# Pairing the adaLN weight chunks beside the main weight stream (sync and tensor queues), and prefetching the S5 quarter inputs on the gpsimd queue

A Trainium2 kernel in raw Bass, reviewed for correctness before it was run.

## The reference

~~~python
import math
import jax, jax.numpy as jnp
from jax import lax
import numpy as np
D_MODEL = 2048
BATCH = 1
SEQ = 128
DEPTH = 2
DEC_BATCH = 1
DEC_SEQ = 128
PAST_LEN = 128
GRID_W = 64
N_MIXERS = 2
N_HEADS = 16
HEAD_DIM = D_MODEL // N_HEADS
NA_ROWS_MAX = 8
NA_COLS = 16
RPB_R = 2 * NA_ROWS_MAX - 1
RPB_C = 2 * NA_COLS - 1
S5_CH = 16
S5_GROUPS = D_MODEL // S5_CH
S5_P = 64
Q_BLOCK = 128
EPS = 1e-6
DT_MIN = 0.001
DT_MAX = 0.1
kernel_name = "hybrid_na_s5_prefix_denoise_step"
def _rmsnorm(x, g):
    xf = x.astype(jnp.float32)
    y = xf * lax.rsqrt(jnp.mean(xf * xf, axis=-1, keepdims=True) + EPS)
    return (y * g.astype(jnp.float32)).astype(x.dtype)
def _pre(x, cond, g, w_ada, b_ada):
    shift, scale, gate = jnp.split(jax.nn.silu(cond) @ w_ada + b_ada, 3, axis=-1)
    h = _rmsnorm(x, g) * (1 + scale) + shift
    return h, gate
def _na_proj(h, w_in):
    b, l, _ = h.shape
    q, k, v, z = jnp.split(h @ w_in, 4, axis=-1)
    shp = (b, l, N_HEADS, HEAD_DIM)
    return q.reshape(shp), k.reshape(shp), v.reshape(shp), z
def _ctx_attention(q, k, v):
    b, l, h, d = q.shape
    nblk = l // Q_BLOCK
    qb = jnp.moveaxis(q.reshape(b, nblk, Q_BLOCK, h, d), 1, 0)
    scale = HEAD_DIM ** -0.5
    def blk(qi):
        s = jnp.einsum("bqhd,bkhd->bhqk", qi, k).astype(jnp.float32) * scale
        p = jax.nn.softmax(s, axis=-1).astype(v.dtype)
        return jnp.einsum("bhqk,bkhd->bqhd", p, v)
    o = lax.map(blk, qb)
    return jnp.moveaxis(o, 0, 1).reshape(b, l, h, d)
def _latent_na(q, k, v, k_ctx, v_ctx, rpb):
    b, n, h, d = q.shape
    rows = n // GRID_W
    kr = min(NA_ROWS_MAX, rows)
    qg = q.reshape(b, rows, GRID_W, h, d)
    kg = k.reshape(b, rows, GRID_W, h, d)
    vg = v.reshape(b, rows, GRID_W, h, d)
    col = jnp.arange(GRID_W)
    c0 = jnp.clip(col - NA_COLS // 2, 0, GRID_W - NA_COLS)
    col_ok = (col[None, :] >= c0[:, None]) & (col[None, :] < c0[:, None] + NA_COLS)
    dc_idx = jnp.clip(col[None, :] - col[:, None] + NA_COLS - 1, 0, RPB_C - 1)
    scale = HEAD_DIM ** -0.5
    neg = jnp.float32(-1e30)
    def row_block(r):
        r0 = jnp.clip(r - kr // 2, 0, rows - kr)
        qr = lax.dynamic_index_in_dim(qg, r, axis=1, keepdims=False)
        kw = lax.dynamic_slice_in_dim(kg, r0, kr, axis=1)
        vw = lax.dynamic_slice_in_dim(vg, r0, kr, axis=1)
        dr_idx = r0 + jnp.arange(kr) - r + NA_ROWS_MAX - 1
        bias = rpb[:, dr_idx[:, None, None], dc_idx[None, :, :]]
        bias = jnp.transpose(bias, (0, 2, 1, 3)).astype(jnp.float32)
        s_loc = jnp.einsum("bqhd,bikhd->bhqik", qr, kw).astype(jnp.float32) * scale + bias[None]
        s_loc = jnp.where(col_ok[None, None, :, None, :], s_loc, neg)
        s_ctx = jnp.einsum("bqhd,bjhd->bhqj", qr, k_ctx).astype(jnp.float32) * scale
        s = jnp.concatenate([s_loc.reshape(b, h, GRID_W, kr * GRID_W), s_ctx], axis=-1)
        p = jax.nn.softmax(s, axis=-1).astype(v.dtype)
        p_loc = p[..., : kr * GRID_W].reshape(b, h, GRID_W, kr, GRID_W)
        p_ctx = p[..., kr * GRID_W:]
        return (jnp.einsum("bhqik,bikhd->bqhd", p_loc, vw)
                + jnp.einsum("bhqj,bjhd->bqhd", p_ctx, v_ctx))
    o = lax.map(row_block, jnp.arange(rows))
    return jnp.moveaxis(o, 0, 1).reshape(b, n, h, d)
def _na_out(x, o, z, gate, w_out):
    b, l = x.shape[:2]
    out = (o.reshape(b, l, D_MODEL) * jax.nn.silu(z)) @ w_out
    return x + gate * out
def _na_layer_ctx(x, c_ctx, p):
    g, w_ada, b_ada, w_in, rpb, w_out = p
    h, gate = _pre(x, c_ctx, g, w_ada, b_ada)
    q, k, v, z = _na_proj(h, w_in)
    o = _ctx_attention(q, k, v)
    return _na_out(x, o, z, gate, w_out), k, v
def _na_layer_lat(x, cond, k_ctx, v_ctx, p):
    g, w_ada, b_ada, w_in, rpb, w_out = p
    h, gate = _pre(x, cond, g, w_ada, b_ada)
    q, k, v, z = _na_proj(h, w_in)
    o = _latent_na(q, k, v, k_ctx, v_ctx, rpb)
    return _na_out(x, o, z, gate, w_out)
def _s5_discretise(a_re, a_im, log_dt, b_re, b_im):
    a_re = a_re.astype(jnp.float32)
    a_im = a_im.astype(jnp.float32)
    b_re = b_re.astype(jnp.float32)
    b_im = b_im.astype(jnp.float32)
    dt = jnp.exp(log_dt.astype(jnp.float32))[:, None]
    mag = jnp.exp(a_re * dt)
    ab_re = mag * jnp.cos(a_im * dt)
    ab_im = mag * jnp.sin(a_im * dt)
    den = a_re * a_re + a_im * a_im
    nr = ab_re - 1.0
    f_re = (nr * a_re + ab_im * a_im) / den
    f_im = (ab_im * a_re - nr * a_im) / den
    bb_re = f_re[..., None] * b_re - f_im[..., None] * b_im
    bb_im = f_re[..., None] * b_im + f_im[..., None] * b_re
    return ab_re, ab_im, bb_re, bb_im
def _complex_combine(e1, e2):
    a1r, a1i, b1r, b1i = e1
    a2r, a2i, b2r, b2i = e2
    return (a2r * a1r - a2i * a1i, a2r * a1i + a2i * a1r,
            a2r * b1r - a2i * b1i + b2r, a2r * b1i + a2i * b1r + b2i)
def _s5_scan(ug, a_re, a_im, log_dt, b_re, b_im, h0):
    ab_re, ab_im, bb_re, bb_im = _s5_discretise(a_re, a_im, log_dt, b_re, b_im)
    bu_re = jnp.einsum("blgc,gpc->blgp", ug, bb_re)
    bu_im = jnp.einsum("blgc,gpc->blgp", ug, bb_im)
    if h0 is not None:
        h0r, h0i = h0
        bu_re = bu_re.at[:, 0].add(ab_re * h0r - ab_im * h0i)
        bu_im = bu_im.at[:, 0].add(ab_re * h0i + ab_im * h0r)
    ar = jnp.broadcast_to(ab_re, bu_re.shape)
    ai = jnp.broadcast_to(ab_im, bu_re.shape)
    _, _, hr, hi = lax.associative_scan(_complex_combine, (ar, ai, bu_re, bu_im), axis=1)
    return hr, hi
def _s5_readout(hr, hi, c_re, c_im):
    return (jnp.einsum("blgp,gcp->blgc", hr, c_re.astype(jnp.float32))
            - jnp.einsum("blgp,gcp->blgc", hi, c_im.astype(jnp.float32)))
def _s5_layer(x, cond, p, init, return_state):
    (g, w_ada, b_ada, w_in, a_re, a_im, log_dt, b_re, b_im, c_re, c_im,
     d_skip, w_glu, b_glu, w_out) = p
    bsz, l, _ = x.shape
    h, gate = _pre(x, cond, g, w_ada, b_ada)
    u, z = jnp.split(h @ w_in, 2, axis=-1)
    uf = u.astype(jnp.float32)
    ug = uf.reshape(bsz, l, S5_GROUPS, S5_CH)
    if init is None:
        h0f, h0b = None, None
    else:
        st = init.astype(jnp.float32)
        h0f, h0b = (st[:, 0, 0], st[:, 0, 1]), (st[:, 1, 0], st[:, 1, 1])
    hfr, hfi = _s5_scan(ug, a_re[0], a_im[0], log_dt[0], b_re[0], b_im[0], h0f)
    hbr, hbi = _s5_scan(ug[:, ::-1], a_re[1], a_im[1], log_dt[1], b_re[1], b_im[1], h0b)
    y = _s5_readout(hfr, hfi, c_re[0], c_im[0]) + _s5_readout(hbr, hbi, c_re[1], c_im[1])[:, ::-1]
    y = y.reshape(bsz, l, D_MODEL) + d_skip.astype(jnp.float32) * uf
    y = jax.nn.gelu(y).astype(x.dtype)
    y = y * jax.nn.sigmoid(y @ w_glu + b_glu)
    out = (y * jax.nn.silu(z)) @ w_out
    x_new = x + gate * out
    if return_state:
        final = jnp.stack([jnp.stack([hfr[:, -1], hfi[:, -1]], axis=1),
                           jnp.stack([hbr[:, -1], hbi[:, -1]], axis=1)], axis=1)
        return x_new, final
    return x_new
def setup_inputs(seed: int = 0) -> dict:
    key = jax.random.key(seed)
    ks = jax.random.split(key, 32)
    f32 = jnp.float32
    d = D_MODEL
    sd = d ** -0.5
    def nrm(k, shape, s=1.0):
        return jax.random.normal(k, shape, f32) * s
    n_idx = jnp.arange(S5_P, dtype=f32)
    return {
        "x_prompt": nrm(ks[0], (BATCH, SEQ, d)),
        "x_sample": nrm(ks[1], (DEC_BATCH, DEC_SEQ, d)),
        "cache_l0_k": nrm(ks[2], (DEC_BATCH, PAST_LEN, N_HEADS, HEAD_DIM)),
        "cache_l0_v": nrm(ks[3], (DEC_BATCH, PAST_LEN, N_HEADS, HEAD_DIM)),
        "state_l1_s5": nrm(ks[4], (DEC_BATCH, 2, 2, S5_GROUPS, S5_P), 0.5),
        "c": nrm(ks[5], (DEC_BATCH, d)),
        "c_ctx": nrm(ks[6], (d,)),
        "l0_norm_g": 1.0 + nrm(ks[7], (d,), 0.1),
        "l0_w_ada": nrm(ks[8], (d, 3 * d), 0.5 * sd),
        "l0_b_ada": nrm(ks[9], (3 * d,), 0.01),
        "l0_w_in": nrm(ks[10], (d, 4 * d), sd),
        "l0_rpb": nrm(ks[11], (N_HEADS, RPB_R, RPB_C), 0.1),
        "l0_w_out": nrm(ks[12], (d, d), sd),
        "l1_norm_g": 1.0 + nrm(ks[13], (d,), 0.1),
        "l1_w_ada": nrm(ks[14], (d, 3 * d), 0.5 * sd),
        "l1_b_ada": nrm(ks[15], (3 * d,), 0.01),
        "l1_w_in": nrm(ks[16], (d, 2 * d), sd),
        "l1_a_re": -0.5 + nrm(ks[17], (2, S5_GROUPS, S5_P), 0.01),
        "l1_a_im": jnp.pi * n_idx + nrm(ks[18], (2, S5_GROUPS, S5_P), 0.01),
        "l1_log_dt": jax.random.uniform(ks[19], (2, S5_GROUPS), f32,
                                        minval=math.log(DT_MIN), maxval=math.log(DT_MAX)),
        "l1_b_re": nrm(ks[20], (2, S5_GROUPS, S5_P, S5_CH), (2.0 * S5_CH) ** -0.5),
        "l1_b_im": nrm(ks[21], (2, S5_GROUPS, S5_P, S5_CH), (2.0 * S5_CH) ** -0.5),
        "l1_c_re": nrm(ks[22], (2, S5_GROUPS, S5_CH, S5_P), (2.0 * S5_P) ** -0.5),
        "l1_c_im": nrm(ks[23], (2, S5_GROUPS, S5_CH, S5_P), (2.0 * S5_P) ** -0.5),
        "l1_d": nrm(ks[24], (d,)),
        "l1_w_glu": nrm(ks[25], (d, d), sd),
        "l1_b_glu": nrm(ks[26], (d,), 0.01),
        "l1_w_out": nrm(ks[27], (d, d), sd),
        "final_norm_g": 1.0 + nrm(ks[28], (d,), 0.1),
    }
def reference(x_prompt, x_sample, cache_l0_k, cache_l0_v, state_l1_s5, c, c_ctx,
              l0_norm_g, l0_w_ada, l0_b_ada, l0_w_in, l0_rpb, l0_w_out,
              l1_norm_g, l1_w_ada, l1_b_ada, l1_w_in, l1_a_re, l1_a_im, l1_log_dt,
              l1_b_re, l1_b_im, l1_c_re, l1_c_im, l1_d, l1_w_glu, l1_b_glu, l1_w_out,
              final_norm_g):
    params = [
        (l0_norm_g, l0_w_ada, l0_b_ada, l0_w_in, l0_rpb, l0_w_out),
        (l1_norm_g, l1_w_ada, l1_b_ada, l1_w_in, l1_a_re, l1_a_im, l1_log_dt,
         l1_b_re, l1_b_im, l1_c_re, l1_c_im, l1_d, l1_w_glu, l1_b_glu, l1_w_out),
    ]
    caches = [(cache_l0_k, cache_l0_v), (state_l1_s5,)]
    cond = c[:, None, :]
    yp, ys = x_prompt, x_sample
    new_state = []
    for i in range(DEPTH):
        if i % N_MIXERS == 0:
            yp, k_new, v_new = _na_layer_ctx(yp, c_ctx, params[i])
            ys = _na_layer_lat(ys, cond, caches[i][0], caches[i][1], params[i])
            new_state += [k_new, v_new]
        else:
            yp, st_new = _s5_layer(yp, c_ctx, params[i], None, True)
            ys = _s5_layer(ys, cond, params[i], caches[i][0], False)
            new_state.append(st_new)
    y_prompt = _rmsnorm(yp, final_norm_g)
    y_sample = _rmsnorm(ys, final_norm_g)
    new_k_l0, new_v_l0, new_state_l1 = new_state
    return (y_prompt, y_sample, new_k_l0, new_v_l0, new_state_l1)
_drawn_inputs = setup_inputs
def setup_inputs(seed=0):
    import zlib
    import numpy as np
    out = dict(_drawn_inputs(seed))
    spreads = {}
    factors = {'cache_l0_k': 2.937,
     'l0_b_ada': 4.257,
     'l0_rpb': 64.0,
     'l1_b_ada': 3.047,
     'l1_a_re': 20.615,
     'l1_b_glu': 64.0,
     'l1_c_re': 3.219,
     'l1_c_im': 3.234}
    for name, (base, spread) in spreads.items():
        noise = np.random.default_rng([zlib.crc32(name.encode()), seed]).standard_normal(out[name].shape)
        drawn = base * np.exp(spread * noise) if base else spread * noise
        out[name] = __import__('jax').numpy.asarray(drawn.astype(out[name].dtype))
    for name, factor in factors.items():
        out[name] = (out[name] * factor).astype(out[name].dtype)
    return out
~~~

## The kernel before

This version passed the check below.

Parts that the change does not touch are left out, as marked.

~~~python
import math
from contextlib import ExitStack
import concourse.bass as bass
from concourse import mybir
import numpy as np
F32 = mybir.dt.float32
F32R = mybir.dt.float32r
ALU = mybir.AluOpType
ACT = mybir.ActivationFunctionType
AX = mybir.AxisListType.X
P = 128
D = 2048
KT = D // P
NS = 2
BN = 512
CK = 4
NCK = KT // CK
NH = 16
HB = BN // P
EPS = 1e-6
QSCALE = float(P) ** -0.5
GRID_W, NA_COLS, NA_ROWS = 64, 16, 8
NEG = -1e30
S5G, S5P, S5C = 128, 64, 16
CH = 4
NCH = P // CH
M2 = NS * NCH
NW = 4
NR = 16
GW = 2 * NR
NDL = 2 * CH - 1
NQ = 4 * NW
GQ = 2 * NR // 4
B_IN0, B_OUT0, B_IN1, B_GLU, B_OUT1, B_END = 0, 16, 20, 28, 32, 36
A_EARLY = 8
UB = 2 * NCK
NU = B_END * UB
AHEAD = 3
TG = KT // 2
STAGES = (B_IN0, B_OUT0, B_IN1, B_GLU, B_OUT1)
def table_units(n):
    if n < 12:
        steps = ((1, 3, 4, 7, 8), (11, 14, 15, 17, 18), (18, 21, 22, 27, 28))[n % 3] if n else (4, 6, 7, 9, 10)
        return tuple(UB * 4 * (n // 3) + u for u in steps)
    steps = ((2, 5, 6, 8, 9), (9, 11, 12, 14, 15), (16, 18, 19, 21, 22), (23, 25, 26, 28, 29))[n - 12]
    return tuple(UB * B_OUT0 + u for u in steps)
ROUND = 1.5 * 2.0 ** 23
TWO_PI_HI = 6.28125
TWO_PI_LO = 2 * math.pi - TWO_PI_HI
def ada_beside(b):
    if 0 <= b < 12:
        return 8 + b
    if B_OUT0 <= b < B_OUT0 + 4:
        return 20 + b - B_OUT0
    return None
S5_BESIDE = (("u", 0, UB * 22 + 1, 2), ("S", 0, UB * 22 + 3, 9), ("u", 1, UB * 23 + 4, 2), ("S", 1, UB * 23 + 6, 9),
             ("u", 2, UB * 25 + 2, 2))
SCAN_FROM = (UB * 23 + 4, UB * 24 + 7)
SCAN_LAG = 20
def s5_beside(k):
    return next(((step, w, k - first) for step, w, first, n in S5_BESIDE if first <= k < first + n), (None, 0, 0))
def is_gate(a):
    return a % 12 >= 8
def fins(b):
    return sum(1 + is_gate(ada_beside(x)) for x in range(b) if ada_beside(x) is not None)
def fin_bank(b):
    return 4 if b == B_IN1 else 7
def ada_order(b):
    return sum(ada_beside(x) is not None for x in range(b))
def build(nc, d):
    with ExitStack() as ctx:
        K = 1024
        def at(name, shape, off, dt=F32):
            return nc.alloc_sbuf_tensor_at(name, shape, dt, offset=16512 + off)
        def sem(name):
            return ctx.enter_context(nc.semaphore(name))
        raw = at("raw", [P, 4, CK * BN], 0)
        whi = at("whi", [P, 4, 2, BN], 32 * K, F32R)
        wlo = at("wlo", [P, 4, 2, 2, BN], 0, F32R)
        araw = at("araw", [P, 2, CK * BN], 64 * K)
        xhi = at("xhi", [P, KT, NS, P], 80 * K, F32R)
        xlo = at("xlo", [P, KT, NS, P], 96 * K, F32R)
        X = at("X", [P, NS, D], 112 * K)
        gate = at("gate", [P, NS, D], 128 * K)
        WA = at("WA", [P, NS, D], 144 * K)
# ... lines 86 to 111 left out
        tmo = at("tmo", [P, 2, BN], ar + 8 * K)
        ce = at("ce", [P, 2, CH + 2, GQ, S5C], 48 * K)
        bt = at("bt", [P, 2, GQ, CH * S5C], 54 * K)
        m2 = at("m2", [P, GQ * CH * S5C], 58 * K)
        bbf = at("bbf", [P, 2, GQ, S5C], 60 * K)
        bbb = at("bbb", [P, 2, GQ, S5C], 61 * K)
        par = at("par", [P, 4, GQ, S5C], 62 * K)
        bs = at("bs", [P, 2, 4, P], m + 2 * K)
        apw = at("apw", [P, 2, CH + 1, S5G], ar + 20 * K + 256)
        ff = at("ff", [P, 2, S5G], ar + 25 * K + 256)
        bb = at("bb", [P, 2, GQ, S5C], ar + 26 * K + 256)
        bands = at("bands", [P, 4, 2, NDL, S5C], ar + 27 * K + 256)
        pw = at("pw", [P, 2, 2, CH, GQ], ar + 30 * K + 768)
        dm = at("dm", [P, 4, 2, S5C], ar + 31 * K + 256)
        tmp = at("tmp", [P, 18, S5G], 128 * K)
        btab2 = at("btab2", [P, NR, 2, P], 48 * K)
        btab3 = at("btab3", [P, NR, 2, P], 0)
        bth = at("bth", [P, 2, NR // 2, 2, P], 64 * K)
        ctab0 = at("ctab0", [P, 4, 2, CH, GQ, S5C], 32 * K)
        ctab1 = at("ctab1", [P, 4, 2, CH, GQ, S5C], 48 * K)
        kd = at("kd", [P, 2, NR, P], 16 * K)
        hy = at("hy", [P, 2, 2, 2 * GW, NCH], 80 * K)
# ... lines 134 to 147 left out
        Y = at("Y", [P, NS, D], 112 * K)
# ... lines 149 to 151 left out
        ps = ctx.enter_context(nc.psum_tensor("ps", [P, 8, BN], F32))
        band_d = nc.dram_tensor("band_scratch", (NW, 4, 4, 2, S5C, NDL * S5C), F32).ap()
        bt_d = nc.dram_tensor("btab_scratch", (NW, P, NR * 2 * P), F32).ap()
        ct_d = nc.dram_tensor("ctab_scratch", (NW, P, 4, 2 * CH * GQ * S5C), F32).ap()
        u_d = nc.dram_tensor("u_scratch", (NS * P, D), F32).ap()
        x_keep = nc.dram_tensor("x_keep", (P, NS * D), F32).ap()
        gate_keep = nc.dram_tensor("gate_keep", (P, NS * D), F32).ap()
        y_d = nc.dram_tensor("y_scratch", (NS * P, D), F32).ap()
        s_const, s_pole, s_par, s_x = sem("const_in"), sem("poles_in"), sem("params_in"), sem("x_in")
        s_raw = [sem(f"raw_in{i}") for i in range(4)]
        s_araw = [sem(f"araw_in{i}") for i in range(2)]
        s_hi, s_lo, s_wused = sem("w_hi"), sem("w_lo"), sem("w_used")
        s_ada0, s_ada1 = sem("ada_early_used"), sem("ada_used")
        s_cz, s_cond, s_adasb = sem("cond_zero"), sem("cond_ready"), sem("ada_sb")
        s_adaE, s_adaEout = sem("ada_early_fin"), sem("ada_early_out")
        s_adafin, s_adaout, s_bg = sem("ada_fin"), sem("ada_out"), sem("bgate_in")
# ... lines 168 to 172 left out
        s_bsout = [sem(f"b_stored{i}") for i in range(2)]
        s_ctm, s_ends, s_bbm = sem("c_table"), sem("c_ends"), sem("bb_ready")
        s_ctout, s_dm, s_f = sem("c_stored"), sem("skip_in"), sem("s5_factors")
        s_band, s_bandsb, s_bandd, s_bandout = sem("band_pe"), sem("band_sb"), sem("band_d"), sem("band_stored")
# ... lines 177 to 201 left out
        def wait_evacuated(eng, b):
# ... lines 203 to 206 left out
            elif b < B_GLU:
                eng.wait_ge(s_evA, NS * (B_OUT0 + b - B_IN1 + 1))
            else:
                eng.wait_ge(s_evV, NS * (B_IN1 - B_OUT0 + b - B_GLU + 1))
        def chain(eng, s):
            n = [0]
            def mark(ins):
                n[0] += 1
                ins.then_inc(s, 1)
                eng.wait_ge(s, n[0])
            return mark
        @block.sync
        def _(sp):
            for name, dst in (("condT", condT), ("ident", ident), ("perm", perm), ("selbc", selbc),
                              ("sel2", sel2), ("bT", bT), ("gT", gT)):
                sp.dma_start(dst[:], d[name]).then_inc(s_const, 16)
            for e in range(A_EARLY * NCK):
                if e >= 4:
                    sp.wait_ge(s_ada0, e - 3)
                sp.dma_start(raw[:, e % 4], d["wada"][e // NCK, :, e % NCK]).then_inc(s_raw[e % 4], 16)
            def half_b_table(n):
                if n == 0:
                    for half in range(2):
                        sp.wait_ge(s_bsout[half], 16 * NQ)
                    sp.wait_ge(s_ctout, 16 * NQ)
                    sp.wait_ge(s_bandout, 128 * NW)
                    sp.wait_ge(s_ada1, NCK * ada_order(B_END))
                if n >= 2:
                    sp.wait_ge(s_S, NR // 2 * (n - 1))
                half = NR // 2 * 2 * P
                sp.dma_start(bth[:, n % 2].rearrange("p r i c -> p (r i c)"),
                             bt_d[n // 2, :, n % 2 * half:(n % 2 + 1) * half]).then_inc(s_bth[n % 2], 16)
                if n == 3:
                    sp.dma_start(btab2[:].rearrange("p r i c -> p (r i c)"), bt_d[2]).then_inc(s_bt[0], 16)
            def load_tables():
                def y_tables(w):
                    sp.dma_start((ctab0, ctab1)[w % 2][:].rearrange("p q i t g c -> p q (i t g c)"), ct_d[w]).then_inc(s_ct[w % 2], 16)
                    for e in range(2):
                        for s in range(CH):
                            p0 = e * CH * S5C + s * S5C
                            k0 = (CH - 1 - s) * S5C
                            sp.dma_start(kd[p0:p0 + S5C, w % 2, :, e * 64:e * 64 + 64],
                                         band_d[w, :, :, e].rearrange("q j c k -> c (q j) k")[:, :, k0:k0 + 64]).then_inc(s_kd[w % 2], 16)
                sp.wait_ge(s_wused, UB * B_GLU - 4)
                sp.dma_start(btab3[:].rearrange("p r i c -> p (r i c)"), bt_d[3]).then_inc(s_bt[1], 16)
                sp.wait_ge(s_kdz, 1)
                for w in range(NW):
                    if w == 1:
                        sp.wait_ge(s_S, NR * NW)
                    if w >= 2:
                        sp.wait_ge(s_y, 4 * (w - 1))
                    y_tables(w)
            for g in range(B_END * NCK):
                b, c = g // NCK, g % NCK
                if g in (84, 85, 98, 100):
                    half_b_table((84, 85, 98, 100).index(g))
                if g == B_GLU * NCK:
                    load_tables()
                    sp.wait_ge(s_S, NR * NW)
                if g == B_GLU * NCK + 2:
                    sp.wait_ge(s_y, 4 * NW)
                if g < 4:
                    sp.wait_ge(s_ada0, A_EARLY * NCK - 3 + g)
                else:
                    sp.wait_ge(s_wused, 2 * (g - 3))
                sp.dma_start(raw[:, g % 4], d["w"][b, :, c]).then_inc(s_raw[g % 4], 16)
                b, c = (g - 3) // NCK, (g - 3) % NCK
                if ada_beside(b) is not None:
                    n = NCK * ada_order(b) + c
                    if n >= 2:
                        sp.wait_ge(s_ada1, n - 1)
                    sp.dma_start(araw[:, n % 2], d["wada"][ada_beside(b), :, c]).then_inc(s_araw[n % 2], 16)
            for c in range(NCK):
                sp.wait_ge(s_fin, c + 1)
                cols = slice(c * BN, (c + 1) * BN)
                sp.dma_start(d["y"][:, :, cols].rearrange("s p c -> p s c"), X[:, :, cols]).then_inc(s_out, 16)
            sp.wait_ge(s_out, 64)
        @block.gpsimd
        def _(pool):
            seq = chain(pool, s_pool)
            for name, dst in (("ldt", tmp[:, 0]), ("are", tmp[:, 1]), ("aim", tmp[:, 2])):
                pool.dma_start(dst, d[name]).then_inc(s_pole, 16)
            for st in range(NS):
                pool.dma_start(WA[:, st], d["x"][st]).then_inc(s_x, 16)
            pool.dma_start(dm[:], d["dm"][0]).then_inc(s_dm, 16)
            seq(nc.gpsimd.memset(bbf[:], 0.0))
            seq(nc.gpsimd.memset(bbb[:], 0.0))
            def quarter(n):
                fwd, bwd = slice(0, S5P), slice(S5P, P)
                w, gs = n // 4, slice(n * GQ, (n + 1) * GQ)
                if n >= 1:
                    pool.wait_ge(s_ctm, 2 * n)
                    pool.wait_ge(s_ends, n)
                pool.dma_start(par[:], d["par"][n]).then_inc(s_par, 16)
                pool.wait_ge(s_pow, 1)
                a = apw[:, :, :, gs]
                seq(nc.gpsimd.tensor_copy(pw[fwd, 0], a[fwd][:, :, ::-1][:, :, 1:CH + 1]))
                seq(nc.gpsimd.tensor_copy(pw[bwd, 0], a[bwd][:, :, 0:CH]))
                seq(nc.gpsimd.tensor_copy(pw[fwd, 1], a[fwd][:, :, 1:CH + 1]))
                nc.gpsimd.tensor_copy(pw[bwd, 1], a[bwd][:, :, ::-1][:, :, 0:CH]).then_inc(s_pw, 1)
                pool.wait_ge(s_pw, n + 1)
                if n >= 1 and n % 4 == 0:
                    store_bands(w - 1)
                    pool.dma_start(dm[:], d["dm"][w]).then_inc(s_dm, 16)
                pool.wait_ge(s_bbm, n + 1)
                if n >= 1:
                    pool.wait_ge(s_band, n)
                    pool.wait_ge(s_ctout, 16 * n)
                seq(nc.gpsimd.tensor_copy(bbf[fwd], bb[fwd]))
                seq(nc.gpsimd.tensor_copy(bbb[bwd], bb[bwd]))
                for j in (0, CH + 1):
                    seq(nc.gpsimd.tensor_copy(ce[:, 0, j], par[:, 2]))
                    last = nc.gpsimd.tensor_scalar(ce[:, 1, j], par[:, 3], -1.0, None, ALU.mult)
                    if j == 0:
                        seq(last)
                last.then_inc(s_ends, 1)
                pool.wait_ge(s_ends, n + 1)
                pool.wait_ge(s_ctm, 2 * (n + 1))
                pool.dma_start(ct_d[w, :, n % 4].rearrange("p (i x) -> p i x", i=2),
                               ce[:, :, 1:CH + 1].rearrange("p i t g c -> p i (t g c)")).then_inc(s_ctout, 16)
            def store_bands(w):
                pool.wait_ge(s_bandd, 4 * (w + 1))
                for j in range(4):
                    for e in range(2):
                        p0 = 32 * j + 16 * e
                        pool.dma_start(band_d[w, :, j, e].rearrange("q c k -> c q k"),
                                       bands[p0:p0 + 16, :, e].rearrange("p q k c -> p q (k c)")).then_inc(s_bandout, 16)
            def gate_bias(i):
                pool.dma_start(bgate[:], d["bgate"][i].partition_broadcast(P)).then_inc(s_bg, 16)
            gate_bias(0)
            for hb in range(NH // HB):
                if hb >= 1:
                    pool.wait_ge(s_pv, hb)
                for name, dst in (("bias", bias_b), ("kcT", kc_b), ("vc", vc_b)):
                    pool.dma_start(dst[:], d[name][hb]).then_inc(s_attin, 16)
                if hb == 1:
                    pool.wait_ge(s_adaout, 6)
                    gate_bias(3)
                if hb == 2:
                    pool.wait_ge(s_adaout, 8)
                    gate_bias(4)
                quarter(3 * hb)
                quarter(3 * hb + 1)
                pool.wait_ge(s_evA, NS * (4 * hb + 2))
                pool.dma_start(d["new_k"][:, hb * BN:(hb + 1) * BN], qkvz[:, 1, 0]).then_inc(s_kvout, 16)
                if hb == 0:
                    pool.wait_ge(s_adaout, 2)
                    gate_bias(1)
                quarter(3 * hb + 2)
                pool.wait_ge(s_evA, NS * (4 * hb + 3))
                pool.dma_start(d["new_v"][:, hb * BN:(hb + 1) * BN], qkvz[:, 2, 0]).then_inc(s_kvout, 16)
                if hb == 0:
                    pool.wait_ge(s_adaout, 4)
                    gate_bias(2)
            pool.wait_ge(s_og, 8)
            pool.wait_ge(s_kvout, 16 * 8)
            for st in range(NS):
                pool.dma_start(X[:, st], d["x"][st]).then_inc(s_x2in, 16)
            quarter(12)
            for i in range(1, 4):
                quarter(12 + i)
                pool.wait_ge(s_adaout, 16 + 2 * i)
                gate_bias(4 + i)
            store_bands(NW - 1)
            for half in range(2):
                pool.wait_ge(s_bsout[half], 16 * NQ)
            for w in range(NW):
                for src, dst, ri, sign in ((0, 0, 0, 1.0), (0, 1, 1, 1.0), (1, 0, 1, -1.0), (1, 1, 0, 1.0)):
                    o = coef[:, w, src, dst].rearrange("p (x s) -> p x s", s=NS)
                    power = apw[:, ri, CH, w * GW:(w + 1) * GW].unsqueeze(2).to_broadcast([P, GW, NS])
                    last = nc.gpsimd.tensor_scalar(o, power, sign, None, ALU.mult)
                    if (w, src, dst) != (NW - 1, 1, 1):
                        seq(last)
            last.then_inc(s_factors, 1)
            pool.wait_ge(s_factors, 1)
            pool.wait_ge(s_bandout, 128 * NW)
# ... lines 383 to 420 left out
            for w in range(NW):
                pool.wait_ge(s_yout[w], 32)
                if w == 0:
                    pool.wait_ge(s_hy, 6)
                    pool.wait_ge(s_hyf, 6)
                cols = slice(w * BN, (w + 1) * BN)
                pool.dma_start(Y[:, :, cols], y_d[:, cols].rearrange("(s p) c -> p s c", s=NS)).then_inc(s_yin[w], 16)
            pool.wait_ge(s_y, 4 * NW)
# ... lines 429 to 443 left out
        def _(pe):
            mm = nc.tensor.matmul
            tr = nc.tensor.transpose
            def ada_chunk(bank, rhs, c):
                for j in range(CK):
                    last = mm(ps[32 * j:32 * j + 32, bank], cT32[:, c * CK + j], rhs[:, j * BN:(j + 1) * BN],
                              start=c == 0, stop=c == NCK - 1)
                return last
            def ada_columns(a, out):
# ... lines 453 to 458 left out
            def ada_early(a):
                if a >= 2:
                    pe.wait_ge(s_adasb, a - 1)
                for c in range(NCK):
                    pe.wait_ge(s_raw[c], 16 * (a + 1))
                    last = ada_chunk(4 if a % 2 == 0 else 1, raw[:, c], c)
                    last.then_inc(s_ada0, 1)
            def tables(k):
                for n in range(NQ):
                    units = table_units(n)
                    for half in range(2):
                        if k == units[1] + half:
                            if half == 0:
                                pe.wait_ge(s_btm, 2 * (n + 1))
                                pe.wait_ge(s_xlo, TG * (1 + n // 12))
                                if n >= 3:
                                    pe.wait_ge(s_og, 2 * min(n // 3, 4))
                                if n < 12 and n % 3 == 1:
                                    pe.wait_ge(s_qTsb, 2 * (n // 3 + 1))
                                if n < 12 and n % 3 == 2:
                                    pe.wait_ge(s_kTsb, 2 * (n // 3 + 1))
                                if n >= 1:
                                    pe.wait_ge(s_bandd, n)
                            for r in range(2):
                                for ri in range(2):
                                    c0 = (2 * r + ri) * P
                                    src = bt[:, ri, 4 * half + 2 * r:4 * half + 2 * r + 2].rearrange("p e c -> p (e c)")
                                    last = tr(ps[:, 5 + half, c0:c0 + P], src, ident[:])
                            last.then_inc(s_btT, 1)
                    if k == units[3]:
                        pe.wait_ge(s_ctm, 2 * (n + 1))
                        pe.wait_ge(s_ends, n + 1)
                        pe.wait_ge(s_bs, 2 * n + 1)
                        if n < 12 and n % 3 == 2:
                            pe.wait_ge(s_sub, 3 * (n // 3 + 1))
                        for half in range(2):
                            for ri in range(2):
                                for j in range(4):
                                    lhs = (bbf, bbb)[half][:, ri, 2 * j:2 * j + 2].rearrange("p e c -> p (e c)")
                                    j0 = (0, 2)[half]
                                    rhs = ce[:, ri, j0:j0 + CH].rearrange("p s (j e) c -> p e s j c", e=2)[:, :, :, j]
                                    out = ps[32 * j:32 * j + 32, 5, half * P:(half + 1) * P]
                                    last = mm(out.rearrange("p (e s c) -> p e s c", e=2, c=S5C), lhs, rhs,
                                              start=ri == 0, stop=ri == 1)
                        last.then_inc(s_band, 1)
            for a in range(A_EARLY):
                ada_early(a)
                pe.wait_ge(s_adasb, a + 1)
                last = ada_columns(a, ps[:, 0, 8 * a:8 * a + 8])
            last.then_inc(s_adaE, 1)
# ... lines 509 to 523 left out
            def unit(b, u):
                k0 = UB * b + u
                if b in STAGES:
                    pe.wait_ge(s_xlo, TG * STAGES.index(b) + u + 1)
                if u == 0 and b >= 2:
                    wait_evacuated(pe, b - 2)
                pe.wait_ge(s_lo, k0 + 1)
# ... lines 531 to 544 left out
            def attention(hb, b, u):
# ... lines 546 to 559 left out
                if (j, u) == (2, 7):
                    pe.wait_ge(s_kTsb, 2 * (hb + 1))
                    pe.wait_ge(s_bs, 2 * (3 * hb + 3))
                    pe.wait_ge(s_attin, 48 * (hb + 1))
                    pe.wait_ge(s_adaout, fins(b))
                    for h in range(HB):
                        c = slice(h * P, (h + 1) * P)
                        mm(ps[:, 5, c], qT[:, 0, c], kT[:, 0, c], start=True, stop=True)
                        mm(ps[:, 6, c], qT[:, 1, c], kT[:, 1, c], start=True, stop=True)
                        last = mm(ps[:, 7, c], qT[:, 1, c], kc_b[:, c], start=True, stop=True)
                    last.then_inc(s_sc, 1)
                if (j, u) == (3, 6):
                    pe.wait_ge(s_prob, 3 * (hb + 1))
                    pe.wait_ge(s_bandd, 3 * hb + 3)
                    pe.wait_ge(s_adaout, fins(b))
                    for i in range(3):
                        for h in range(HB):
                            c = slice(h * P, (h + 1) * P)
                            last = tr(ps[:, 5 + i, c], pr[:, i, c], ident[:])
                    last.then_inc(s_pT, 1)
                if (j, u) == (3, 7):
                    wait_evacuated(pe, 4 * hb + 2)
                    pe.wait_ge(s_pTsb, 3 * (hb + 1))
                    for h in range(HB):
                        c = slice(h * P, (h + 1) * P)
                        mm(ps[:, 5, c], pT[:, 0, c], qkvz[:, 2, 0, c], start=True, stop=True)
                        mm(ps[:, 6, c], pT[:, 1, c], qkvz[:, 2, 1, c], start=True, stop=False)
                        last = mm(ps[:, 6, c], pT[:, 2, c], vc_b[:, c], start=False, stop=True)
                    last.then_inc(s_pv, 1)
            def modulation(b, u):
                a0 = ada_beside(b - 1)
                a1 = ada_beside(b)
                if a0 is not None and u == 2:
                    pe.wait_ge(s_adasb, A_EARLY + ada_order(b))
                    if fins(b - 1) > 0:
                        pe.wait_ge(s_adaout, fins(b - 1))
                    if b % 4 == 3 and b < B_OUT0:
                        pe.wait_ge(s_sub, 3 * (b // 4 + 1))
                    elif 4 <= b < B_OUT0:
                        pe.wait_ge(s_pTsb, 3 * (b // 4))
                    if is_gate(a0):
                        last = mm(ps[:, fin_bank(b)], selbc[:, 0], adasb[:, a0 % 2], start=True, stop=True)
                    else:
                        last = ada_columns(a0, ps[:, fin_bank(b)])
                    last.then_inc(s_adafin, 1)
                if a0 is not None and u == 4 and is_gate(a0):
                    pe.wait_ge(s_adaout, fins(b - 1) + 1)
                    mm(ps[:, fin_bank(b)], selbc[:, 1], adasb[:, a0 % 2], start=True, stop=True).then_inc(s_adafin, 1)
                if a1 is not None and u % 2 == 1:
                    c = u // 2
                    if c == 0:
                        pe.wait_ge(s_adasb, A_EARLY + ada_order(b))
                    n = NCK * ada_order(b) + c
                    pe.wait_ge(s_araw[n % 2], 16 * (n // 2 + 1))
                    ada_chunk(4, araw[:, n % 2], c).then_inc(s_ada1, 1)
            def s5_transposed(w, i):
                n = 4 * w + i
                if i == 0:
                    pe.wait_ge(s_u2p, w + 1)
                    if w >= 1:
                        pe.wait_ge(s_STsb, 8 * w)
                if n >= 2:
                    pe.wait_ge(s_uTsb, 2 * (n - 1))
                for v in range(4):
                    src = u2p[:, 4 * (i // 2) + v]
                    out = ps[:, 5 + n % 2, v * P:(v + 1) * P]
                    if i % 2 == 0:
                        last = tr(out, src, ident[:])
                    else:
                        last = mm(out, src, perm[:], start=True, stop=True)
                last.then_inc(s_uT, 1)
            def s5_sums(w, j):
                if j == 0:
                    pe.wait_ge(s_uTsb, 8 * (w + 1))
                    if w == 0:
                        pe.wait_ge(s_adaout, fins(B_END))
                    if w >= 2:
                        pe.wait_ge(s_bt[w - 2], 16)
                for r in (2 * j, 2 * j + 1) if j < NR // 2 else ():
                    n = NR // 2 * w + j
                    if n >= 2 and r % 2 == 0:
                        pe.wait_ge(s_Ssb, n - 1)
                    if w < 2:
                        h = 2 * w + r // 8
                        if r % 8 == 0:
                            pe.wait_ge(s_bth[h % 2], 16 * (w + 1))
                        table = bth[:, h % 2, r % 8]
                    else:
                        table = (btab2, btab3)[w - 2][:, r]
                    for dr, src in ((0, utf(w)[:, r]), (1, utr[:, r])):
                        out = ps[:, (4, 7)[n % 2], r % 2 * 2 * P:(r % 2 + 1) * 2 * P].rearrange("p (i c) -> p i c", i=2)[
                            :, :, dr * S5P:(dr + 1) * S5P]
                        last = mm(out, src, table[:, :, dr * S5P:(dr + 1) * S5P], start=True, stop=True)
                    last.then_inc(s_S, 1)
                if j >= 1:
                    n = NR // 2 * w + j - 1
                    pe.wait_ge(s_Ssb, n + 1)
                    if n >= 2:
                        pe.wait_ge(s_STsb, n - 1)
                    for k in range(2):
# ... lines 660 to 682 left out
            for b in range(B_END):
                if b == B_OUT0:
                    pe.wait_ge(s_og, 8)
                if b == B_IN1:
                    pe.wait_ge(s_bandd, NQ)
                    pe.wait_ge(s_bs, 2 * NQ)
                if b == B_GLU:
                    wait_evacuated(pe, B_GLU - 1)
# ... lines 691 to 710 left out
                for u in range(UB):
                    if b in STAGES and u + AHEAD < TG:
                        transposed(STAGES.index(b), u + AHEAD)
                    unit(b, u)
# ... lines 715 to 725 left out
        def _(act):
# ... lines 727 to 740 left out
            def scale_rows(i, src, dst):
                act.wait_ge(s_rstd, 2 * i + 1)
                af(stat[:, 8 * i + 4:8 * i + 6], stat[:, 8 * i + 2:8 * i + 4], ACT.Sqrt).then_inc(s_stat, 1)
                act.wait_ge(s_rstd, 2 * i + 2)
                for c in range(NCK):
                    cols = slice(c * BN, (c + 1) * BN)
                    for st in range(NS):
                        last = af(dst[:, st, cols], src[:, st, cols], ACT.Copy, scale=stat[:, 8 * i + 6 + st:8 * i + 7 + st])
# ... lines 749 to 755 left out
            def adasb_early(a):
                act.wait_ge(s_ada0, NCK * (a + 1))
                af(adasb[:, a % 2], ps[:, 4 if a % 2 == 0 else 1], ACT.Copy).then_inc(s_adasb, 1)
            def tables(k):
                for n in range(NQ):
                    units = table_units(n)
                    for half in range(2):
                        if k == units[1] + half:
                            if n >= 1:
                                act.wait_ge(s_bsout[half], 16 * n)
                            act.wait_ge(s_btT, 2 * n + half + 1)
                            af(bs[:, half].rearrange("p x c -> p (x c)"), ps[:, 5 + half], ACT.Copy).then_inc(s_bs, 1)
                            c0 = (n % 4 * 2 + half) * BN
                            act.wait_ge(s_bs, 2 * n + half + 1)
                            act.dma_start(bt_d[n // 4, :, c0:c0 + BN], bs[:, half].rearrange("p x c -> p (x c)")).then_inc(s_bsout[half], 16)
                    if k == units[3]:
                        if n >= 4 and n % 4 == 0:
                            act.wait_ge(s_bandout, 128 * (n // 4))
                        act.wait_ge(s_band, n + 1)
                        bank = ps[:, 5]
                        af(bands[:, n % 4, :, CH - 1:NDL], bank[:, 0:P].rearrange("p (e k c) -> p e k c", e=2, c=S5C), ACT.Copy)
                        af(bands[:, n % 4, :, 0:CH - 1], bank[:, P:2 * P].rearrange("p (e k c) -> p e k c", e=2, c=S5C)[
                            :, :, 0:CH - 1], ACT.Copy).then_inc(s_bandsb, 1)
            for a in range(A_EARLY):
                adasb_early(a)
                if a == 2:
                    act.wait_ge(s_x, 32)
                    for c in range(NCK):
                        square_sums(WA, c, junk_bank, NS * c)
                if a == 3:
                    act.wait_ge(s_stat, 8)
                    scale_rows(0, WA, WA)
            def split(k):
                g = k // 2
                act.wait_ge(s_raw[g % 4], 16 * (A_EARLY * NCK // 4 + g // 4 + 1))
                if k >= 4:
                    act.wait_ge(s_wused, k - 3)
                src = raw[:, g % 4, (k % 2) * 2 * BN:(k % 2 + 1) * 2 * BN]
                af(whi[:, k % 4].rearrange("p k c -> p (k c)"), src, ACT.Copy).then_inc(s_hi, 1)
            def high(i, g):
                n = TG * i + g
                act.wait_ge(s_tp, n + 1)
                done = TG // 2 * (i // 2) + g // 2 + 1
                if i in (0, 2) and g % 2 == 0:
                    act.wait_ge(s_taff, done)
                elif i in (0, 2):
# ... lines 802 to 814 left out
            def evacuate_in0(b):
                hb, j = b // 4, b % 4
                if hb >= 1:
# ... lines 818 to 822 left out
                    elif j == 2:
                        act.wait_ge(s_pv, hb)
                        act.wait_ge(s_kvout, 32 * hb)
                    else:
                        act.wait_ge(s_og, 2 * hb)
                for st in range(NS):
                    af(qkvz[:, j, st], ps[:, 2 * (b % 2) + st], ACT.Silu if j == 3 else ACT.Copy).then_inc(s_evA, 1)
            def attention(hb, j, u):
                if (j, u) == (1, 3):
# ... lines 832 to 851 left out
            def s5_transposed(w, i):
                act.wait_ge(s_uT, 4 * w + i + 1)
                if i == 0:
                    act.wait_ge(s_zero, 1 + w // 2)
                if i == 1 and w >= 1:
                    act.wait_ge(s_S, NR * w)
                for e in range(2):
                    h = slice(e * M2, (e + 1) * M2)
                    dst = (utf(w) if i % 2 == 0 else utr)[h]
                    dst = dst.rearrange("p (g v) m -> p v g m", g=2)[:, 4 * (i // 2):4 * (i // 2) + 4, :, h]
                    af(dst, ps[h, 5 + i % 2].rearrange("p (v g m) -> p v g m", v=4, g=2), ACT.Copy).then_inc(s_uTsb, 1)
            def s5_sums(w, j):
                if j < NR // 2:
# ... lines 865 to 868 left out
                    af(ss[:].rearrange("p r c -> p (r c)"), ps[:, (4, 7)[n % 2]], ACT.Copy).then_inc(s_Ssb, 1)
                if j == 1 and w == 0:
                    act.wait_ge(s_kept, 32)
                    act.wait_ge(s_xn, 8)
# ... lines 873 to 880 left out
            def s5_backward(w):
# ... lines 882 to 886 left out
                for ri in range(2):
                    dst = hy[S5P:P, w % 2, ri]
                    af(dst[:, :, NCH - 1], h0[S5P:P, w, ri], ACT.Copy)
                    af(dst[:, :, 0:NCH - 1], src[S5P:P, ri, :, 0:NCH - 1][:, :, ::-1], ACT.Copy).then_inc(s_hy, 1)
            def s5_outputs(w):
                if w >= 2:
# ... lines 893 to 907 left out
            for k in range(-4, NU):
# ... lines 909 to 913 left out
                if k >= 0 and u == 0 and ada_beside(b - 1) is not None:
                    a = ada_beside(b - 1)
                    act.wait_ge(s_ada1, NCK * ada_order(b))
                    if ada_order(b) > 2:
                        act.wait_ge(s_adafin, fins(b - 1))
                    af(adasb[:, a % 2], ps[:, 4], ACT.Copy).then_inc(s_adasb, 1)
                if 0 <= b < B_OUT0:
                    attention(b // 4, b % 4, u)
# ... lines 922 to 984 left out
        def _(dve):
# ... lines 986 to 1038 left out
            def b_table(n):
                dve.wait_ge(s_par, 16 * (n + 1))
                dve.wait_ge(s_pw, n + 1)
                if n >= 1:
                    dve.wait_ge(s_ends, n)
                    dve.wait_ge(s_btT, 2 * n)
                bre, bim = par[:, 0], par[:, 1]
# ... lines 1046 to 1058 left out
                for ri in range(2):
                    out = bt[:, ri].rearrange("p g k -> p (g k)")
                    times(out, pw[:, 0, 0], bb[:, ri])
                    seq(times(m2[:], pw[:, 0, 1], bb[:, 1 - ri]))
                    tt(out, out, m2[:], ALU.add if ri else ALU.subtract).then_inc(s_btm, 1)
                    dve.wait_ge(s_btm, 2 * n + ri + 1)
            def c_table(n):
# ... lines 1066 to 1072 left out
                for ri in range(2):
# ... lines 1074 to 1078 left out
                    else:
                        last = nc.vector.scalar_tensor_tensor(out, out, -1.0, m2[:], ALU.mult, ALU.subtract)
                    last.then_inc(s_ctm, 1)
                    dve.wait_ge(s_ctm, 2 * n + ri + 1)
            def add_diagonals(n):
                dve.wait_ge(s_bandsb, n + 1)
# ... lines 1085 to 1220 left out
            def s5_forward(w):
# ... lines 1222 to 1226 left out
                for ri in range(2):
                    dst = hy[0:S5P, w % 2, ri]
                    nc.vector.tensor_copy(dst[:, :, 0], h0[0:S5P, w, ri])
                    nc.vector.tensor_copy(dst[:, :, 1:NCH], src[0:S5P, ri, :, 0:NCH - 1]).then_inc(s_hyf, 1)
            for k in range(-4, NU):
                if k + 4 < NU and not 0 <= k + 4 - UB * B_GLU < 4:
# ... lines 1233 to 1311 left out
_OUTS = {"y": (NS, P, D), "new_k": (P, D), "new_v": (P, D), "new_state": (2, 2, S5G, S5P)}
# ... lines 1313 to 1369 left out
def kernel(**inputs):
# ... lines 1371 to 1374 left out
    d = {name: nc.dram_tensor("in_" + name, a.shape, mybir.dt.from_np(a.dtype), kind="ExternalInput").ap()
         for name, a in arrays.items()}
    for name, shape in _OUTS.items():
        d[name] = nc.dram_tensor("out_" + name, shape, F32, kind="ExternalOutput").ap()
# ... lines 1379 to 1384 left out
~~~

## The change

The modulation matmuls that run beside the main weight stream are grouped, so the tensor engine takes two `araw` chunks at every fourth unit instead of one at every second. The sync queue follows: it preloads the first two chunks before the main loop, then issues chunks in pairs after odd weight loads. On gpsimd, each quarter's parameter load and power copies move to the end of the preceding quarter, so that the table builders find them ready.

~~~diff
--- before.py
+++ after.py
@@ -255,8 +255,10 @@
                         sp.wait_ge(s_S, NR * NW)
                     if w >= 2:
                         sp.wait_ge(s_y, 4 * (w - 1))
                     y_tables(w)
+            for c in range(2):
+                sp.dma_start(araw[:, c], d["wada"][ada_beside(0), :, c]).then_inc(s_araw[c], 16)
             for g in range(B_END * NCK):
                 b, c = g // NCK, g % NCK
                 if g in (84, 85, 98, 100):
                     half_b_table((84, 85, 98, 100).index(g))
@@ -269,14 +271,15 @@
                     sp.wait_ge(s_ada0, A_EARLY * NCK - 3 + g)
                 else:
                     sp.wait_ge(s_wused, 2 * (g - 3))
                 sp.dma_start(raw[:, g % 4], d["w"][b, :, c]).then_inc(s_raw[g % 4], 16)
-                b, c = (g - 3) // NCK, (g - 3) % NCK
-                if ada_beside(b) is not None:
-                    n = NCK * ada_order(b) + c
-                    if n >= 2:
-                        sp.wait_ge(s_ada1, n - 1)
-                    sp.dma_start(araw[:, n % 2], d["wada"][ada_beside(b), :, c]).then_inc(s_araw[n % 2], 16)
+                b, half = (g // NCK, 1) if g % NCK == 1 else ((g + 1) // NCK, 0)
+                if g % 2 == 1 and ada_beside(b) is not None:
+                    for c in (2 * half, 2 * half + 1):
+                        n = NCK * ada_order(b) + c
+                        if n >= 2:
+                            sp.wait_ge(s_ada1, n - 1)
+                        sp.dma_start(araw[:, n % 2], d["wada"][ada_beside(b), :, c]).then_inc(s_araw[n % 2], 16)
             for c in range(NCK):
                 sp.wait_ge(s_fin, c + 1)
                 cols = slice(c * BN, (c + 1) * BN)
                 sp.dma_start(d["y"][:, :, cols].rearrange("s p c -> p s c"), X[:, :, cols]).then_inc(s_out, 16)
@@ -290,22 +293,21 @@
                 pool.dma_start(WA[:, st], d["x"][st]).then_inc(s_x, 16)
             pool.dma_start(dm[:], d["dm"][0]).then_inc(s_dm, 16)
             seq(nc.gpsimd.memset(bbf[:], 0.0))
             seq(nc.gpsimd.memset(bbb[:], 0.0))
-            def quarter(n):
-                fwd, bwd = slice(0, S5P), slice(S5P, P)
-                w, gs = n // 4, slice(n * GQ, (n + 1) * GQ)
-                if n >= 1:
-                    pool.wait_ge(s_ctm, 2 * n)
-                    pool.wait_ge(s_ends, n)
+            fwd, bwd = slice(0, S5P), slice(S5P, P)
+            def quarter_inputs(n):
                 pool.dma_start(par[:], d["par"][n]).then_inc(s_par, 16)
                 pool.wait_ge(s_pow, 1)
+                gs = slice(n * GQ, (n + 1) * GQ)
                 a = apw[:, :, :, gs]
                 seq(nc.gpsimd.tensor_copy(pw[fwd, 0], a[fwd][:, :, ::-1][:, :, 1:CH + 1]))
                 seq(nc.gpsimd.tensor_copy(pw[bwd, 0], a[bwd][:, :, 0:CH]))
                 seq(nc.gpsimd.tensor_copy(pw[fwd, 1], a[fwd][:, :, 1:CH + 1]))
                 nc.gpsimd.tensor_copy(pw[bwd, 1], a[bwd][:, :, ::-1][:, :, 0:CH]).then_inc(s_pw, 1)
                 pool.wait_ge(s_pw, n + 1)
+            def quarter(n):
+                w = n // 4
                 if n >= 1 and n % 4 == 0:
                     store_bands(w - 1)
                     pool.dma_start(dm[:], d["dm"][w]).then_inc(s_dm, 16)
                 pool.wait_ge(s_bbm, n + 1)
@@ -323,8 +325,10 @@
                 pool.wait_ge(s_ends, n + 1)
                 pool.wait_ge(s_ctm, 2 * (n + 1))
                 pool.dma_start(ct_d[w, :, n % 4].rearrange("p (i x) -> p i x", i=2),
                                ce[:, :, 1:CH + 1].rearrange("p i t g c -> p i (t g c)")).then_inc(s_ctout, 16)
+                if n + 1 < NQ:
+                    quarter_inputs(n + 1)
             def store_bands(w):
                 pool.wait_ge(s_bandd, 4 * (w + 1))
                 for j in range(4):
                     for e in range(2):
@@ -333,8 +337,9 @@
                                        bands[p0:p0 + 16, :, e].rearrange("p q k c -> p q (k c)")).then_inc(s_bandout, 16)
             def gate_bias(i):
                 pool.dma_start(bgate[:], d["bgate"][i].partition_broadcast(P)).then_inc(s_bg, 16)
             gate_bias(0)
+            quarter_inputs(0)
             for hb in range(NH // HB):
                 if hb >= 1:
                     pool.wait_ge(s_pv, hb)
                 for name, dst in (("bias", bias_b), ("kcT", kc_b), ("vc", vc_b)):
@@ -604,15 +609,15 @@
                     last.then_inc(s_adafin, 1)
                 if a0 is not None and u == 4 and is_gate(a0):
                     pe.wait_ge(s_adaout, fins(b - 1) + 1)
                     mm(ps[:, fin_bank(b)], selbc[:, 1], adasb[:, a0 % 2], start=True, stop=True).then_inc(s_adafin, 1)
-                if a1 is not None and u % 2 == 1:
-                    c = u // 2
-                    if c == 0:
-                        pe.wait_ge(s_adasb, A_EARLY + ada_order(b))
-                    n = NCK * ada_order(b) + c
-                    pe.wait_ge(s_araw[n % 2], 16 * (n // 2 + 1))
-                    ada_chunk(4, araw[:, n % 2], c).then_inc(s_ada1, 1)
+                if a1 is not None and u % 4 == 3:
+                    for c in (u // 2 - 1, u // 2):
+                        if c == 0:
+                            pe.wait_ge(s_adasb, A_EARLY + ada_order(b))
+                        n = NCK * ada_order(b) + c
+                        pe.wait_ge(s_araw[n % 2], 16 * (n // 2 + 1))
+                        ada_chunk(4, araw[:, n % 2], c).then_inc(s_ada1, 1)
             def s5_transposed(w, i):
                 n = 4 * w + i
                 if i == 0:
                     pe.wait_ge(s_u2p, w + 1)
~~~

## The check

The check is the build for the chip, then a run in the instruction-level simulator with its race detector on. The run must end, and the outputs must be finite and agree with the reference within bounds. The ways it can end:

A. it passes
B. a data race: two accesses to the same memory (SBUF, PSUM or DRAM) that nothing orders, a PSUM bank conflict among them
C. a semaphore race: a wait that different increments can meet, or an increment or clear that is not ordered with a wait and can change what the wait sees
D. deadlock or hang: instructions wait on each other for ever, whether the build finds the cycle, the simulator stops, or the run times out
E. NaN or inf turns up in an output or on the way
F. wrong values: finite, but they differ from the reference by more than the check allows
G. a read of memory that was never written or still holds another tile's data, or an access out of bounds
H. the build refuses the kernel: no space, an operand or instruction that the hardware rules do not allow, or a check of the builder such as low-precision accumulation
I. the chip stops the program with an error

## The review, before the run

**Sync queue: `araw` refill against the raw stream (least trust).** The queue runs in order, so a wait for an `araw` slot also holds back every later `raw` load.

Before the change, for b < 12, chunk n was issued after raw g = n + 3. It waited for chunk n-2, which PE finished at unit k = 2(n-2)+1 = 2g-9. That is older than the unit already demanded by `sp.wait_ge(s_wused, 2 * (g - 3))`, so it cost no lookahead.

After the change, g = 1 gives b = 0, half = 1, n = 2, 3. The waits are `s_ada1 >= 1` and `s_ada1 >= 2`, and raw 2 is issued only after both. PE now produces both increments at `u % 4 == 3`, in block 0 at u = 3.

In general, for odd g with b < 12, the waits are s_ada1 >= g and g+1, and both are met at unit 2g+1. Raw g holds exactly units 2g and 2g+1. SP therefore loads raw g+1 only once PE has used up everything loaded so far.

**Can PE get that far?** ACT and DVE run four units ahead: both loop over `range(-4, NU)`, and DVE's first statement tests `k + 4`. ACT's matching lines are omitted, but `split` must be called there for k+4. ACT iteration 0 therefore starts with split(4), which waits for raw 4//2 = 2. DVE then waits for that split's `s_hi`.

- Block 0: `unit(0, 3)` waits `s_xlo >= 4`, the split of x group 3. PE transposes that group at u = 0 (`u + AHEAD`). If ACT and DVE handle group 3 in iteration 0 after split(4), the loop closes: SP waits for s_ada1, PE for s_xlo, ACT/DVE for raw 2, and raw 2 sits behind SP's wait.
- Block 1, independent of the x groups: after raw 5, SP waits `s_ada1 >= 5`, which is chunk 4. PE reaches it only past `pe.wait_ge(s_adasb, A_EARLY + ada_order(b))`, value 9, which also guards u = 2. ACT makes the ninth copy in iteration k = 8, after the omitted lines. If split(12) is among them, it needs raw 6, which SP has not issued. This is a cycle.

The only escape is for the four-ahead split to come after the other work in each ACT and DVE iteration. DVE's visible first line argues against that.

**Semaphore counts.** Each chunk increments `s_ada1` once and each `araw` slot gets one 16 per refill. `16 * (n // 2 + 1)` matches, including the two preloads. Chunks n = 0..63 are each loaded once: g = 3 mod 4 supplies half 0 of the next block, and g = 63 supplies block 16 with n = 48, 49. No slot is overwritten early, because `n - 1` means chunk n-2 has been read.

**Preloading `araw` before the main loop.** It sits at 64K–80K, clear of raw, `whi`, x, `WA` and `tmp`. Its later tenant `bth` is loaded only after `s_ada1` reaches `NCK * ada_order(B_END)`.

**PSUM bank 4.** A block's accumulation still starts at c = 0 behind `s_adasb` and stops at c = 3. Pairing keeps the order.

**gpsimd prefetch.** `quarter_inputs(n + 1)` follows waits for `s_ends >= n+1` and `s_ctm >= 2(n+1)`, the same conditions that opened the old `quarter(n+1)`. The readers of `par` and `pw` are therefore finished. `bb` is safe: `b_table(n+1)` waits `s_ends >= n+1`, which comes after the pool copies into `bbf` and `bbb`. The prefetch stops at NQ - 1, and `quarter_inputs(0)` needs only the early `s_pow`. Values, shapes and dtypes do not change.

**Chances.** A 6%, B 2%, C 1%, D 88%, E 0.5%, F 1%, G 1%, H 0.3%, I 0.2%.

Forecast: D

## The result

The version deadlocked.

~~~text
DeadlockException: Deadlock detected!
simulate(): machine quiescent with 33 timeline(s) still parked — deadlock:
  core 0 I-11860: parked on DeviceAcquire { device: Engine { engine: Pool, component: WAIT_STAGE }, role: OTHER, parts: DeviceParts { mask: 65535, mode: 0 } }
  core 0 I-1665: parked on DeviceAcquire { device: Engine { engine: PE, component: WAIT_STAGE }, role: OTHER, parts: DeviceParts { mask: 65535, mode: 0 } }
  core 0 I-1665: parked on SemWait { wait: SyncWait { sync_type: semaphore, id: 128, ant_name: Some("x_lo"), wait_mode: sem_ge_imm, wait_value: Some(4), wait_reg: None }, receive_overhead_ns: 29 }
  core 0 I-1666: parked on DeviceAcquire { device: Engine { engine: PE, component: WAIT_STAGE }, role: OTHER, parts: DeviceParts { mask: 65535, mode: 0 } }
  core 0 I-1667: parked on DeviceAcquire { device: Engine { engine: PE, component: WAIT_STAGE }, role: OTHER, parts: DeviceParts { mask: 65535, mode: 0 } }
  core 0 I-1668: parked on DeviceAcquire { device: Engine { engine: PE, component: WAIT_STAGE }, role: OTHER, parts: DeviceParts { mask: 65535, mode: 0 } }
  core 0 I-1670: parked on DeviceAcquire { device: Engine { engine: PE, component: WAIT_STAGE }, role: OTHER, parts: DeviceParts { mask: 65535, mode: 0 } }
  core 0 I-199: parked on SemWait { wait: SyncWait { sync_type: semaphore, id: 114, ant_name: Some("ada_used"), wait_mode: sem_ge_imm, wait_value: Some(1), wait_reg: None }, receive_overhead_ns: 0 }
  core 0 I-698: parked on SemWait { wait: SyncWait { sync_type: semaphore, id: 142, ant_name: Some("bb_ready"), wait_mode: sem_ge_imm, wait_value: Some(1), wait_reg: None }, receive_overhead_ns: 35 }
  core 0 I-700: parked on DeviceAcquire { device: Engine { engine: Pool, component: WAIT_STAGE }, role: OTHER, parts: DeviceParts { mask: 65535, mode: 0 } }
  core 0 I-702: parked on DeviceAcquire { device: Engine { engine: Pool, component: WAIT_STAGE }, role: OTHER, parts: DeviceParts { mask: 65535, mode: 0 } }
  core 0 I-704: parked on DeviceAcquire { device: Engine { engine: Pool, component: WAIT_STAGE }, role: OTHER, parts: DeviceParts { mask: 65535, mode: 0 } }
  core 0 I-706: parked on DeviceAcquire { device: Engine { engine: Pool, component: WAIT_STAGE }, role: OTHER, parts: DeviceParts { mask: 65535, mode: 0 } }
  core 0 I-708: parked on DeviceAcquire { device: Engine { engine: Pool, component: WAIT_STAGE }, role: OTHER, parts: DeviceParts { mask: 65535, mode: 0 } }
  core 0 I-710: parked on DeviceAcquire { device: Engine { engine: Pool, component: WAIT_STAGE }, role: OTHER, parts: DeviceParts { mask: 65535, mode: 0 } }
[cut]
~~~

## The repair

A later version passed the same check. Against the failing version:

~~~diff
--- before.py
+++ after.py
@@ -266,20 +266,20 @@
                     load_tables()
                     sp.wait_ge(s_S, NR * NW)
                 if g == B_GLU * NCK + 2:
                     sp.wait_ge(s_y, 4 * NW)
                 if g < 4:
                     sp.wait_ge(s_ada0, A_EARLY * NCK - 3 + g)
                 else:
                     sp.wait_ge(s_wused, 2 * (g - 3))
                 sp.dma_start(raw[:, g % 4], d["w"][b, :, c]).then_inc(s_raw[g % 4], 16)
-                b, half = (g // NCK, 1) if g % NCK == 1 else ((g + 1) // NCK, 0)
-                if g % 2 == 1 and ada_beside(b) is not None:
+                b, half = (g // NCK - 1, 1) if g % NCK == 1 else (g // NCK, 0)
+                if g % 2 == 1 and (b, half) > (0, 0) and ada_beside(b) is not None:
                     for c in (2 * half, 2 * half + 1):
                         n = NCK * ada_order(b) + c
                         if n >= 2:
                             sp.wait_ge(s_ada1, n - 1)
                         sp.dma_start(araw[:, n % 2], d["wada"][ada_beside(b), :, c]).then_inc(s_araw[n % 2], 16)
             for c in range(NCK):
                 sp.wait_ge(s_fin, c + 1)
                 cols = slice(c * BN, (c + 1) * BN)
                 sp.dma_start(d["y"][:, :, cols].rearrange("s p c -> p s c"), X[:, :, cols]).then_inc(s_out, 16)
~~~

## Why

The fault is the mapping of `araw` chunks to raw loads in the sync queue:

`b, half = (g // NCK, 1) if g % NCK == 1 else ((g + 1) // NCK, 0)`

It asks for chunks too early, and the waits for their slots stand, as before the change, in the queue that also feeds the main weights. At g = 1 it gives b = 0, half = 1, so n = 2 and then n = 3. For n = 2 the queue executes `sp.wait_ge(s_ada1, n - 1)`, that is `s_ada1 >= 1`. The dump shows this wait parked: `ada_used`, value 1. Only n = 2 yields the value 1, so SP stands after raw 1 and before raw 2.

On PE, the first `s_ada1` increments come from `if a1 is not None and u % 4 == 3`, so from u = 3 of block 0. The dump has PE parked on `x_lo >= 4`. In `unit`, `TG * STAGES.index(b) + u + 1` equals 4 only at b = 0, u = 3. PE has therefore not got past that wait of `unit(0, 3)`, and as `s_ada1` is still below 1, the modulation chunks lie behind it.

Raw 0 and raw 1 hold units 0 to 3, so unit 3's weights are loaded; its x group is missing. PE transposes that group at u = 0 (`u + AHEAD`). ACT and DVE, which run the weights four units ahead, still have to split it. `split(4)` reads raw 2 and waits for `s_raw[2]` to reach 16 × (8 + 0 + 1) = 144. The eight early loads into that slot account for only 128.

In code order:
- SP: the wait on `s_ada1`, then the load of raw 2.
- PE: the wait on `s_xlo`, then the chunks that raise `s_ada1`.
- ACT or DVE: work that needs raw 2, then the fourth `s_xlo`.

So SP waits for PE, PE for the x split, and the x split for SP. The third link is inferred. The ACT and DVE loop bodies are left out and the dump is cut, so which of the two engines is stuck, and at which instruction, is not settled. Pool's wait on `bb_ready >= 1` is `pool.wait_ge(s_bbm, n + 1)` in `quarter(0)`. No Pool line stands between SP's wait and raw 2, so this looks like a consequence.

For odd g up to 45, the failing code waits for `s_ada1 >= g + 1`, met at unit 2g + 1, the last unit that raw g contains. The lookahead is gone on every such trip.

The repair changes the mapping to `(g // NCK - 1, 1)` and `(g // NCK, 0)`, which moves each pair four loads later. Now odd g from 5 to 49 issues n = g - 3 and g - 2 and waits for at most `s_ada1 >= g - 3`, met at unit 2g - 7. Raw g already waited for `s_wused >= 2 * (g - 3)`, which covers units up to 2g - 7. The new wait asks for no later unit than the one already demanded. At g = 5, for example, it needs unit 3 while raw 0 to 5 are already issued.

The guard `(b, half) > (0, 0)` skips g = 1, where b = -1, and g = 3, whose chunks 0 and 1 are preloaded before the loop. Without it those two would be loaded twice. This is a cure, since the circular demand is gone.

The PE pairing, the preload and the gpsimd prefetch stay as they were in the version that passes. None of them needed undoing, though the pairing is what moved the first increment from u = 1 to u = 3.

## On a chip

It should hang on a chip as well: the same waits stand in the same queues, and if the inferred third link holds, no timing can satisfy them. This rests on the printed code, on the simulator's deadlock and on the Trainium skill's "DMA: Bandwidth & Descriptors", which says the issuing sequencer does a DMA's semaphore wait before dispatch. It was not run on a chip.

## The review in hindsight

The review was right. The deciding step was to turn the new waits into unit numbers: "both are met at unit 2g+1. Raw g holds exactly units 2g and 2g+1." That shows SP waiting for PE to use up everything already loaded, while the rest of the pipeline needs four units more. Its block 0 cycle names `s_xlo >= 4` on PE and `s_ada1` on SP, which are the waits the dump prints.

Two statements claim more than the text supports: "ACT iteration 0 therefore starts with split(4)" and "DVE then waits for that split's `s_hi`". The call's place inside the ACT loop and the DVE wait are both left out. The review covers this by naming the one ordering that would escape the cycle. The run shows that this escape was not available in block 0. The block 1 cycle it adds was never reached, so it remains not run.

## What to carry to other kernels

When a prefetch into a small ring is issued from the queue that carries the main stream, turn its slot wait into the main stream's own step numbers. Check whether it asks for a later step than the wait that stream already makes; if it does, check that every engine can reach that step with what has been loaded so far. When the consumer is batched, its first increment can come later, so recompute every wait on that semaphore and check whether the issue point has to move with it. Count in the lookahead of the other engines: having the weights for the current step loaded is not enough if another engine must first work on later ones.
